# A change to a kernel

A Trainium2 kernel in raw Bass. Each change is traced through the code before it is run; then its result is given, and at the end why.

## The inputs

From the reference program:

~~~python
D_MODEL = 1024
BATCH = 1
SEQ = 2048
DEPTH = 1
DEC_BATCH = 8
DEC_SEQ = 16
PAST_LEN = 128
CHUNK = 64
D_CONV = 512
CONV_WIDTH = 31
D_SG = 512
SG_HEADS = 4
SG_HEAD_DIM = D_SG // SG_HEADS
SG_CHUNK = 128
D_MIX = D_CONV + D_SG
N_MEM = 256
X_HEADS = 4
X_HEAD_DIM = D_MODEL // X_HEADS
N_GROUPS = 4
EXPERTS_PER_GROUP = 8
N_EXPERTS = N_GROUPS * EXPERTS_PER_GROUP
TOP_K = 2
D_EXPERT = 512
MOE_BLOCK = 128
EPS = 1e-6
kernel_name = "hybrid_conv_sgmlp_memxattn_hmoe_stream_step"
~~~

The reference program's inputs, by name, type and shape:

~~~text
x_prompt: float32 [1, 2048, 1024]
x_sample: float32 [8, 16, 1024]
mem_prompt: float32 [1, 256, 1024]
state_conv: float32 [1, 8, 30, 512]
cache_mem_k: float32 [1, 8, 256, 4, 256]
cache_mem_v: float32 [1, 8, 256, 4, 256]
g_mix: float32 [1, 1024]
w_in: float32 [1, 1024, 2048]
conv_w: float32 [1, 31, 512]
conv_b: float32 [1, 512]
ln_conv_g: float32 [1, 512]
ln_conv_b: float32 [1, 512]
ln_v_g: float32 [1, 512]
ln_v_b: float32 [1, 512]
w_sg: float32 [1, 4, 128, 128]
b_sg: float32 [1, 4, 128]
w_out: float32 [1, 1024, 1024]
g_mem: float32 [1, 1024]
w_mk: float32 [1, 1024, 1024]
w_mv: float32 [1, 1024, 1024]
g_xattn: float32 [1, 1024]
w_xq: float32 [1, 1024, 1024]
w_xo: float32 [1, 1024, 1024]
g_ffn: float32 [1, 1024]
w_router_group: float32 [1, 1024, 4]
b_router_group: float32 [1, 4]
w_router_expert: float32 [1, 4, 1024, 8]
b_router_expert: float32 [1, 4, 8]
w_expert_gate: float32 [1, 32, 1024, 512]
w_expert_up: float32 [1, 32, 1024, 512]
w_expert_down: float32 [1, 32, 512, 1024]
g_final: float32 [1024]
~~~

## The kernel

This version passes the check below. Parts that the changes do not touch are left out, as marked.

~~~python
from contextlib import ExitStack, contextmanager
import numpy as np
import concourse.bass as bass
from concourse import mybir
F32 = mybir.dt.float32
I32 = mybir.dt.int32
U32 = mybir.dt.uint32
ALU = mybir.AluOpType
ACT = mybir.ActivationFunctionType
X = mybir.AxisListType.X
P = 128
D = 1024
KD = D // P
NT = 17
# ... lines 15 to 20 left out
HEADS, HD = 4, 256
NMEM = 256
SCALE = HD ** -0.5
NG, EPG, NE = 4, 8, 32
# ... lines 25 to 29 left out
LANES = 2
HALF = P // LANES
EPL = NE // LANES
# ... lines 33 to 36 left out
QUAD = 32
QUADS = P // QUAD
# ... lines 39 to 56 left out
def need(eng, sem, value):
    if isinstance(value, int) and value <= 0:
        return
    eng.wait_ge(sem, value)
# ... lines 61 to 69 left out
def build(nc, I, O):
# ... lines 71 to 86 left out
    with top:
        def alloc(stack):
            def sb(name, shape, dt=F32):
                return stack.enter_context(nc.sbuf_tensor(name, shape, dt))
            def pb(name, shape, dt=F32):
                return stack.enter_context(nc.psum_tensor(name, shape, dt))
            def sem(name):
                handle = stack.enter_context(nc.semaphore(name))
                if stack in stages:
                    stage_sems.append(handle)
                return handle
            return sb, pb, sem
        sb, _, sem = alloc(top)
        mixb_d = nc.dram_tensor("mixb_scratch", [NT, P, DC], F32, kind="Internal").ap()
# ... lines 101 to 106 stand in the diff
        mhalf = sb("mhalf", [P, 1])
        gcol = sb("gcol", [P, 3 * KD])
# ... lines 109 to 112 left out
        wr = sb("router_w", [P, KD, NG + NE])
        br = sb("router_b", [P, NG + NE])
        W = sb("W", [P, SLOTS * EXPERT_COLS])
# ... lines 116 to 118 left out
        w_xo = W[:, 8192:16384].rearrange("p (k n) -> p k n", k=KD)
# ... lines 120 to 123 left out
        spare = [W[:, 32768 + D * i:32768 + D * i + D] for i in range(4)]
# ... lines 125 to 136 left out
        wr_here = sem("wr_here")
# ... lines 138 to 157 left out
        def load_split(sp, dst, src, signal):
            for q in range(QUADS):
                r = slice(QUAD * q, QUAD * q + QUAD)
                c = slice(D // QUADS * q, D // QUADS * q + D // QUADS)
                sp.dma_start(dst[r, :].rearrange("r (b c) -> r b c", b=QUADS),
                             src[:, c].rearrange("(b r) c -> r b c", r=QUAD)).then_inc(signal, 16)
        def turn_split(dve, dst, src):
            return dve.transpose(dst.rearrange("p k (b r) -> p b k r", r=QUAD), src.rearrange("p (b a k) -> p b k a", b=QUADS, a=QUAD))
        def row(dram, t):
            return dram[bass.ds(t.v, 1), :, :].rearrange("a p d -> (a p) d")
        with one_stage() as st:
            sb, pb, sem = alloc(st)
            x_in = [spare[0]]
            xn = x_in[0]
# ... lines 172 to 211 left out
            pst = pb("a_pst", [P, 4, P])
# ... lines 213 to 229 left out
            with nc.Block() as block:
                @block.sync
                def _(sp):
# ... lines 233 to 257 left out
                    def load_win(bank):
                        c = COL[bank]
                        sp.dma_start(w_in[bank], I["w_in"][0][:, c:c + 512].rearrange(kview, p=P)).then_inc(win_here[bank], 16)
                    def setup():
# ... lines 262 to 267 left out
                        sp.dma_start(mem, I["mem_prompt"].rearrange("b (m p) d -> p (b m) d", p=P)).then_inc(S["mem_here"], 16)
                        sp.dma_start(gv, I["ln_v_g"].partition_broadcast(P).rearrange("p a d -> p (a d)")).then_inc(S["v_consts"], 16)
                        sp.dma_start(bv, I["ln_v_b"].partition_broadcast(P).rearrange("p a d -> p (a d)")).then_inc(S["v_consts"], 16)
                        sp.dma_start(sgw, I["w_sg"][0].rearrange("h i j -> i h j")).then_inc(S["sg_here"], 16)
                        sp.wait_ge(S["sgs_zero"], 1)
                        for q in range(SEQS):
                            r = slice(SLEN * q, SLEN * q + SLEN)
                            sp.dma_start(sgw_s[r, :, r], I["w_sg"][0][:, 0:SLEN, 0:SLEN].rearrange("h i j -> i h j")).then_inc(S["sg_here"], 16)
                        sp.dma_start(bsg[:], I["b_sg"][0].rearrange("h i -> i h"), allow_slow_non_contiguous=True).then_inc(S["small_here"], 16)
# ... lines 277 to 279 left out
                        sp.dma_start(prow[0:31, :], I["conv_w"][0]).then_inc(S["small_here"], 16)
                        sp.dma_start(prow[31:32, :], I["conv_b"]).then_inc(S["small_here"], 16)
                        sp.dma_start(prow[32:33, :], I["ln_conv_g"]).then_inc(S["small_here"], 16)
                        sp.dma_start(prow[33:34, :], I["ln_conv_b"]).then_inc(S["small_here"], 16)
                        sp.dma_start(hrow, I["state_conv"][0].rearrange("(a b) r c -> (b r) a c", a=2)).then_inc(S["small_here"], 16)
                        sp.dma_start(O["state_s"][:, 0:HIST - SLEN, :], I["state_conv"][0][:, SLEN:HIST, :]).then_inc(S["hist_out"], 16)
                        sp.wait_ge(S["table_set"], 7)
                        sp.dma_start(table_d.rearrange("(p q) a -> p (q a)", p=P), tabf.rearrange("p q a -> p (q a)")).then_inc(S["table_sent"], 16)
                        sp.dma_start(h3_d[0:P, :], zrow).then_inc(S["table_sent"], 16)
                        sp.dma_start(x2_d[0, :, :], zrow).then_inc(S["table_sent"], 16)
                    def step(s):
# ... lines 291 to 294 left out
                        if isinstance(s.v, int) and s.v == 2:
# ... lines 296 to 301 left out
                            sp.dma_start(w_out, I["w_out"][0].rearrange(kview, p=P)).then_inc(wout_here, 16)
                        if s.at(-3).exists():
                            load_b(s.at(-3))
# ... lines 305 to 313 stand in the diff
                        if s.v == NT:
                            sp.wait_ge(S["u_psum"], NT)
                            sp.dma_start(w_mv, I["w_mv"][0].rearrange(kview, p=P)).then_inc(wmv_here, 16)
# ... lines 317 to 328 left out
                        if s.v == NT + 2:
                            sp.wait_ge(S["kv_psum"], 4)
                            sp.dma_start(w_xq, I["w_xq"][0].rearrange("(p k) n -> p k n", p=P)).then_inc(wxq_here, 16)
# ... lines 332 to 341 left out
                    sp.wait_ge(wr_here, 16 * (NG + 3))
# ... lines 343 to 345 left out
                def _(pool):
                    pool.memset(ident[:], 0.0).then_inc(S["ident_set"], 1)
# ... lines 348 to 359 left out
                    def masks():
                        pool.wait_ge(S["sg_here"], 16 * (SEQS + 1))
                        for w in (sgw, sgw_s):
                            pool.affine_select(out=w, in_=w, compare_op=ALU.is_ge, fill=0.0, base=0,
                                               pattern=[[0, HEADS], [-1, P]], channel_multiplier=1).then_inc(S["sg_masked"], 1)
# ... lines 365 to 374 left out
                        pool.tensor_scalar(rs[:, t.par:t.par + 1], ss[:, t.par:t.par + 1], EPS, None, ALU.add).then_inc(S["eps"], 1)
                        pool.wait_ge(S["eps"], t.v + 1)
                        pool.tensor_tensor(rs[:, t.par:t.par + 1], rs[:, t.par:t.par + 1], mhalf[:], ALU.pow).then_inc(S["rstd"], 1)
# ... lines 378 to 414 left out
                def _(act):
# ... lines 416 to 419 left out
                    def keep_kv(n):
# ... lines 421 to 423 left out
                        act.activation((K if n < 4 else V)[:, m, c:c + 512], psz[2 + n % 2][:], ACT.Copy,
                                       scale=mrs[:, m, 1:2]).then_inc(S["kv_sbuf"], 1)
# ... lines 426 to 448 left out
                    def step(s):
# ... lines 450 to 470 left out
                        if t.exists():
                            act.wait_ge(S["ynmr"], t.v + 1)
                            act.wait_ge(S["squares"], min(s.v + 2, NT))
                            act.activation(yn, psy[:].rearrange("p c n -> p (c n)"), ACT.Identity, bias=yrs[:, 1:2],
                                           scale=yrs[:, 0:1]).then_inc(S["ynormed"], 1)
# ... lines 476 to 852 left out
        with one_stage() as st:
# ... lines 854 to 856 left out
            VT = sb("q_VT", [P, 8, NMEM])
# ... lines 858 to 860 left out
            pst = [pb(f"q_pst{i}", [P, 8, P]) for i in range(2)]
            psm = [pb(f"q_psm{i}", [P, D]) for i in range(2)]
            names = "x_here squares eps rstd normed t_psum t_done m_psum m_done".split()
            S = {n: sem("q_" + n) for n in names}
            with nc.Block() as block:
# ... lines 866 to 878 left out
                def _(pool):
                    pool.wait_ge(S["squares"], 1)
                    settle(pool)
                    pool.tensor_scalar(rs[:, 0:1], ss[:], EPS, None, ALU.add).then_inc(S["eps"], 1)
                    pool.wait_ge(S["eps"], 1)
                    pool.tensor_tensor(rs[:, 1:2], rs[:, 0:1], mhalf[:], ALU.pow).then_inc(S["rstd"], 1)
                @block.scalar
                def _(act):
                    act.wait_ge(S["x_here"], 16)
                    act.activation(h2T[:].rearrange("p k n -> p (k n)"), xs[:], ACT.Square, scale=1 / 32, accum_out=ss[:]).then_inc(S["squares"], 1)
                    act.wait_ge(S["rstd"], 1)
                    act.wait_ge(S["squares"], 1)
                    act.activation(h2T[:], xs[:].rearrange("p (j k) -> p k j", k=KD),
                                   ACT.Copy, scale=rs[:, 1:2]).then_inc(S["normed"], 1)
                    def keep_b(j, c):
                        act.wait_ge(S["m_psum"], j + 1)
                        act.activation(B[:, c, :], psm[j % 2][:], ACT.Copy).then_inc(S["m_done"], 1)
                    def keep_a(j, h, half):
                        act.wait_ge(S["m_psum"], j + 1)
                        for d in range(4):
                            k = 4 * half + d
                            last = act.activation(A[:, k, NMEM * h:NMEM * h + NMEM], psm[j % 2][:, NMEM * d:NMEM * d + NMEM], ACT.Copy,
                                                  scale=gx[:, k:k + 1])
# ... lines 902 to 908 left out
                def _(dve):
                    for m in range(2):
                        dve.wait_ge(S["t_psum"], m + 1)
                        dve.tensor_copy(VT[:, :, P * m:P * m + P], pst[m][:]).then_inc(S["t_done"], 1)
                    for c in range(8):
# ... lines 914 to 916 left out
                        dve.tensor_copy(wxqT[c % 4][:], pst[c % 2][:].rearrange("p k n -> p (k n)")).then_inc(S["t_done"], 1)
                    dve.wait_ge(S["t_psum"], 11)
                    dve.wait_ge(gx_here, 16)
                    dve.tensor_tensor(h2T[:], pst[0][:], gx[:].unsqueeze(2).to_broadcast([P, KD, P]), ALU.mult).then_inc(S["t_done"], 1)
                    dve.wait_ge(S["t_psum"], 12)
                    dve.tensor_copy(qT[:], pst[1][:]).then_inc(S["t_done"], 1)
                @block.tensor
                def _(pe):
                    def turn_v(m):
                        for c in range(8):
                            last = pe.transpose(pst[m][:, c, :], V[:, m, P * c:P * c + P], ident[:])
                        last.then_inc(S["t_psum"], 1)
                    def turn_w(c):
                        pe.wait_ge(S["t_done"], c + 1)
                        for d in range(KD):
                            last = pe.transpose(pst[c % 2][:, d, :], w_xq[:, d, P * c:P * c + P], ident[:])
                        last.then_inc(S["t_psum"], 1)
# ... lines 934 to 944 stand in the diff
                        pe.wait_ge(S["t_done"], 2 * h + 4)
                        for d in range(4):
                            r = slice(P * (4 * half + d), P * (4 * half + d) + P)
                            for k in range(2):
                                last = pe.matmul(psm[j % 2][:, NMEM * d:NMEM * d + NMEM], wxqT[(2 * h + k) % 4][:, r], KT[:, 2 * h + k, :],
# ... lines 950 to 956 left out
                    for h in range(HEADS):
# ... lines 958 to 993 left out
        with one_stage() as st:
# ... lines 995 to 999 left out
            prob = sb("s_prob", [P, HEADS, NMEM])
# ... lines 1001 to 1013 left out
            with nc.Block() as block:
# ... lines 1015 to 1038 left out
                def _(act):
# ... lines 1040 to 1049 left out
                    for h in range(HEADS):
                        last = act.activation(prob[:, h, :], pss[:, h, :], ACT.Exp, bias=nb[:, h:h + 1], scale=SCALE,
                                              accum_out=sm[:, h:h + 1])
# ... lines 1053 to 1077 left out
                    dve.tensor_tensor(prob[:], prob[:], rc[:].unsqueeze(2).to_broadcast([P, HEADS, NMEM]), ALU.mult).then_inc(S["prob_done"], 1)
                    dve.wait_ge(S["pT_psum"], 1)
                    spread(dve.tensor_copy, psa[:], 1, "pT_done")
# ... lines 1081 to 1083 left out
                def _(pe):
# ... lines 1085 to 1122 left out
                    pe.wait_ge(S["prob_done"], 1)
# ... lines 1124 to 1127 left out
                    pe.wait_ge(S["pT_done"], 4)
                    values(0)
                    values(1).then_inc(S["o_psum"], 1)
                    pe.wait_ge(S["o_done"], 2)
                    for c in range(8):
                        last = pe.transpose(psb[:, c, :], o_tok[:, P * c:P * c + P], ident[:])
                    last.then_inc(S["oT_psum"], 1)
        def load_part(eng, e, base, n, r):
            name, k, here = (("w_expert_gate", KD, gate_here), ("w_expert_up", KD, up_here), ("w_expert_down", KE, down_here))[n]
            need(eng, here, 16 * r)
            if not isinstance(r, int):
                settle(eng)
            dst = W[:, base + 4096 * n:base + 4096 * n + 4096] if isinstance(base, int) else W[:, bass.ds(base + 4096 * n, 4096)]
            eng.dma_start(dst.rearrange("p (k n) -> p k n", k=k),
                          I[name][0][bass.ds(e, 1), :, :].rearrange("a (k p) n -> p (a k) n", p=P)).then_inc(here, 16)
        with one_stage() as st:
            sb, pb, sem = alloc(st)
            x1r = [sb(f"r_x1r{i}", [P, D]) for i in range(2)]
# ... lines 1146 to 1153 stand in the diff
            ss1 = sb("r_ss1", [P, 1])
            rs1 = sb("r_rs1", [P, 2])
            mx = sb("r_mx", [P, HEADS])
            nb = sb("r_nb", [P, HEADS])
            sm = sb("r_sm", [P, HEADS])
            rc = sb("r_rc", [P, HEADS])
# ... lines 1160 to 1162 left out
            iota4 = sb("r_iota4", [P, NG])
# ... lines 1164 to 1171 left out
            gif = sb("r_gif", [P, 2])
# ... lines 1173 to 1192 left out
            pst = pb("r_pst", [P, KD, P])
# ... lines 1194 to 1228 left out
            hT = x1r[0][:, 0:KE * P].rearrange("p (k n) -> p k n", k=KE)
            yb = x2
            gl = gf
            junk_f = x1r[0][:, 512:1024]
            zb = h3
            small = wr[:].rearrange("p k n -> p (k n)")
# ... lines 1235 to 1240 left out
            sample = h3T[:].rearrange("p k n -> p (k n)")
            psg = pss[:, 0:2, :].rearrange("p h n -> p (h n)")
            psu = pss[:, 2:4, :].rearrange("p h n -> p (h n)")
            psp = psk[:].rearrange("p (j n) -> p j n", j=4)
            psh = psr[:].rearrange("p (j n) -> p j n", j=4)
# ... lines 1246 to 1252 stand in the diff
            x1n_here = [sem(f"r_x1n_here{i}") for i in range(2)]
# ... lines 1254 to 1259 stand in the diff
                     "hT_lo hT_hi").split()
            T = {n: sem("e_" + n) for n in e_names}
            F = {n: sem("f_" + n) for n in "gl_here squares summed rstd scaled oidx added sidx sample_here sample_square sample_sum sample_rstd sample_done sample_out ending_rows ending_scaled".split()}
# ... lines 1263 to 1285 left out
            with nc.Block() as block:
                @block.sync
                def _(sp):
                    def load_n(i):
                        need(sp, S["h2T_done"], i - 3)
                        load_split(sp, x1n[i % 2], x1_d[ORDER[i], :, :], x1n_here[i % 2])
                    def load_r(i):
                        need(sp, S["x2_done"], i - 1)
                        sp.dma_start(x1r[i % 2][:], x1_d[ORDER[i], :, :]).then_inc(x1r_here[i % 2], 16)
                    def store_x2(i):
                        sp.wait_ge(S["x2_done"], i + 1)
                        sp.dma_start(x2_d[i + 1, :, :], x2[i % 2][:]).then_inc(x2_out[i % 2], 16)
# ... lines 1298 to 1325 stand in the diff
                    sp.dma_start(gl[:], I["g_final"].rearrange("(a d) -> a d", a=1).partition_broadcast(P).rearrange("p a d -> p (a d)")).then_inc(F["gl_here"], 16)
                    sp.wait_ge(T["loads_known"], 1)
                    with sp.Fori(0, NE - 3) as g:
# ... lines 1329 to 1334 left out
                        load_part(sp, e, base, 0, r)
                        sp.wait_ge(T["up_done"], free)
                        settle(sp)
                        load_part(sp, e, base, 1, r)
                        sp.wait_ge(T["down_done"], free)
                        settle(sp)
                        load_part(sp, e, base, 2, r)
# ... lines 1342 to 1345 left out
                    sp.wait_ge(S["r_psum"], NT)
# ... lines 1347 to 1353 left out
                def _(pool):
                    pool.iota(iota4[:], [[1, NG]], base=0, channel_multiplier=0, allow_small_or_imprecise_dtypes=True).then_inc(S["iotas"], 1)
# ... lines 1356 to 1360 left out
                    for lane in range(LANES):
                        pool.iota(first_row[:, lane:lane + 1], [[0, 1]], base=EPL * REG * lane, channel_multiplier=HALF, allow_small_or_imprecise_dtypes=True).then_inc(S["lists"], 1)
                        pool.memset(last_row[:, lane:lane + 1], float(EPL * REG * (lane + 1) - HALF)).then_inc(S["lists"], 1)
                    pool.memset(zero[:], 0.0).then_inc(S["lists"], 1)
                    pool.iota(prio[:, 0:2], [[HALF + 1, 2]], base=HALF - P, channel_multiplier=0, allow_small_or_imprecise_dtypes=True).then_inc(S["lists"], 1)
                    pool.iota(prio[:, 2:EPL], [[1, EPL - 2]], base=4 * HALF - P + 2, channel_multiplier=0, allow_small_or_imprecise_dtypes=True).then_inc(S["lists"], 1)
                    pool.memset(prio[:, EPL:EPL + 1], float(EPL - P)).then_inc(S["lists"], 1)
                    pool.iota(prio[:, EPL + 1:NE], [[1, EPL - 1]], base=3 * HALF - P + EPL + 1, channel_multiplier=0, allow_small_or_imprecise_dtypes=True).then_inc(S["lists"], 1)
                    pool.memset(load[:, 1, 0:1], 1.0).then_inc(S["lists"], 1)
                    pool.iota(load[:, 2, :], [[1, NE]], base=0, channel_multiplier=0, allow_small_or_imprecise_dtypes=True).then_inc(S["lists"], 1)
                    pool.iota(load[:, 3, 0:EPL], [[0, EPL // 2], [EXPERT_COLS, 2]], base=EXPERT_COLS, channel_multiplier=0, allow_small_or_imprecise_dtypes=True).then_inc(S["lists"], 1)
                    pool.memset(load[:, 3, EPL:NE], 0.0).then_inc(S["lists"], 1)
                    pool.iota(slot_base[:], [[0, EPL // 2], [EXPERT_COLS, 2]], base=EXPERT_COLS, channel_multiplier=0).then_inc(S["lists"], 1)
                    pool.iota(place_f[:, 0, :], [[0, 2]], base=PT * P, channel_multiplier=1, allow_small_or_imprecise_dtypes=True).then_inc(S["iotas"], 1)
                    pool.iota(place_f[:, 1:NT, :], [[P, PT], [0, 2]], base=0, channel_multiplier=1, allow_small_or_imprecise_dtypes=True).then_inc(S["iotas"], 1)
                    def rms1(i):
                        pool.wait_ge(S["squares1"], i)
                        need(pool, S["exp_done"], i - 1)
                        settle(pool)
                        pool.tensor_scalar(rs1[:, 0:1], ss1[:], EPS, SCALE ** -2, ALU.add, ALU.mult).then_inc(S["eps1"], 1)
# ... lines 1381 to 1386 left out
                        pool.tensor_scalar(rs[:, 0:1], ss[:, 0:1], EPS, None, ALU.add).then_inc(S["eps"], 1)
                        pool.wait_ge(S["eps"], i + 1)
                        pool.tensor_tensor(rs[:, 1:2], rs[:, 0:1], mhalf[:], ALU.pow).then_inc(S["rstd"], 1)
# ... lines 1390 to 1426 left out
                    def rstd(t):
                        pool.wait_ge(F["summed"], t.v + 1)
                        settle(pool)
                        pool.tensor_tensor(frs[:, t.par:t.par + 1], fsum[:, t.par:t.par + 1], mhalf[:], ALU.pow).then_inc(F["rstd"], 1)
# ... lines 1431 to 1462 left out
                    for i in range(2):
                        pool.wait_ge(scattered[i], 32 * (9 - i))
                        pool.wait_ge(h3_out[i], 16 * (9 - i))
# ... lines 1466 to 1476 left out
                    def work(t, j=-LAST):
# ... lines 1478 to 1501 left out
                        rstd(t)
# ... lines 1503 to 1514 left out
                def _(act):
                    act.dma_start(gf[:], I["g_ffn"].partition_broadcast(P).rearrange("p a d -> p (a d)")).then_inc(S["consts"], 16)
                    def square1(i):
# ... lines 1518 to 1535 stand in the diff
                        last.then_inc(S["exp_done"], 1)
                    def square2(i):
                        act.wait_ge(S["x2_done"], i + 1)
                        need(act, S["rstd"], i)
                        need(act, S["squares"], i)
                        act.activation(junk, x2[i % 2][:], ACT.Square, scale=1 / 32, accum_out=ss[:, 0:1]).then_inc(S["squares"], 1)
                    def gate_exps(i):
                        act.wait_ge(S["ngm"], i + 1)
                        need(act, S["gate2"], i)
                        act.activation(eg[:], lg8[:, 0:NG], ACT.Exp, bias=ngm[:], accum_out=gsum[:]).then_inc(S["gexp"], 1)
# ... lines 1546 to 1557 stand in the diff
                            square2(s - 1)
                        if 0 <= s - 2 < NT - 3:
                            gate_exps(s - 2)
                    pT_out(NT - 1)
                    gate_exps(NT - 3)
                    h3T_out(NT - 2)
                    square2(NT - 1)
                    gate_exps(NT - 2)
                    h3T_out(NT - 1)
# ... lines 1567 to 1570 left out
                    def hT_out(t):
                        act.wait_ge(T["h_turned"], 2 * t.v + 1)
                        act.wait_ge(T["down_done"], t.v + 1)
                        act.activation(hT[:, 0:2, :], psh[:, 0:2, :], ACT.Copy).then_inc(T["hT_lo"], 1)
                    def xT_out(t):
                        act.wait_ge(T["x_turned"], 2 * t.v + 1)
                        need(act, T["up_done"], t.v)
                        act.activation(xT[t.par][:, 0:4, :], pst[:, 0:4, :], ACT.Copy).then_inc(T["xT_done"], 1)
                    gate_exps(NT - 1)
                    act.wait_ge(S["x2_done"], NT - 1)
                    silu(fixed(0))
                    act.wait_ge(S["x2_done"], NT)
                    act.wait_ge(T["h_turned"], 2)
                    for m in range(2):
                        act.activation(hT[:, 2 * m:2 * m + 2, :], psh[:, 2 * m:2 * m + 2, :], ACT.Copy).then_inc(T["hT_hi" if m else "hT_lo"], 1)
                    act.wait_ge(S["s_psum"], NT - 1)
                    xT_out(fixed(1))
                    def squares(t):
                        for m in range(2):
# ... lines 1590 to 1595 left out
                            act.activation(junk_f, yb[t.par][:, 512 * m:512 * m + 512], ACT.Square, scale=1 / 32,
                                           accum_out=fss[:, t.par, m:m + 1]).then_inc(F["squares"], 1)
                    act.wait_ge(S["r_psum"], NT)
                    squares(fixed(0))
                    pairs = count_pairs(act)
                    def work(t, j=-LAST):
# ... lines 1602 to 1605 left out
                        else:
                            act.wait_ge(T["xT_done"], 4 * (pairs + 2))
                            settle(act)
                            act.wait_ge(F["sample_here"], 16)
                            act.activation(pst[:].rearrange("p k n -> p (k n)"), sample, ACT.Square, scale=1 / 32,
                                           accum_out=fss[:, 2, 0:1]).then_inc(F["sample_square"], 1)
                        squares(t)
                    expert_steps(act, pairs, work)
                @block.vector
                def _(dve):
# ... lines 1616 to 1620 left out
                        ins.then_inc(S[name], 1)
                    def h2T_out(i):
# ... lines 1623 to 1628 stand in the diff
                        dve.tensor_reduce(mx[:], pss[:], X, ALU.max).then_inc(S["max_done"], 1)
                        dve.wait_ge(S["max_done"], i)
# ... lines 1631 to 1634 left out
                        need(dve, S["prob_done"], i - 1)
                        dve.reciprocal(rc[:], sm[:]).then_inc(S["rc_done"], 1)
                        dve.wait_ge(S["rc_done"], i)
                        dve.tensor_tensor(prob[:], prob[:], rc[:].unsqueeze(2).to_broadcast([P, HEADS, NMEM]), ALU.mult).then_inc(S["prob_done"], 1)
                    def add_x2(i):
                        dve.wait_ge(S["o_psum"], i + 1)
                        dve.wait_ge(x1r_here[i % 2], 16 * (i // 2 + 1))
                        need(dve, x2_out[i % 2], 16 * (i // 2))
                        dve.tensor_tensor(x2[i % 2][:], psx[:], x1r[i % 2][:], ALU.add).then_inc(S["x2_done"], 1)
# ... lines 1644 to 1650 stand in the diff
                        n, t, par = i + 1, ORDER[i], i % 2
                        dve.wait_ge(S["r_psum"], n)
                        need(dve, S["gexp"], i)
                        put(dve.tensor_tensor(lg8[:, 0:NG], psr[:, 0:NG], br[:, 0:NG], ALU.add), "lg_done")
                        put(dve.tensor_tensor(le[:], psr[:, NG:NG + NE], br[:, NG:NG + NE], ALU.add), "lg_done")
                        dve.wait_ge(S["lg_done"], 2 * n)
                        settle(dve)
                        put(dve.max(gm8[:], lg8[:]), "gmax")
                        dve.wait_ge(S["gmax"], n)
                        put(dve.tensor_scalar(ngm[:], gm8[:, 0:1], -1.0, None, ALU.mult), "ngm")
                        put(dve.max_index(gi8[:], gm8[:], lg8[:]), "gidx")
                        dve.wait_ge(S["gidx"], n)
                        put(dve.tensor_copy(gif[:, 0:1], gi8[:, 0:1]), "gif")
                        dve.wait_ge(S["gif"], 2 * i + 1)
                        put(dve.tensor_scalar(goh[:], iota4[:], gif[:, 0:1], None, ALU.is_equal), "goh")
                        put(dve.tensor_scalar(gif[:, 1:2], gif[:, 0:1], float(EPG), None, ALU.mult), "gif")
# ... lines 1667 to 1681 left out
                        dve.wait_ge(S["gif"], 2 * i + 2)
# ... lines 1683 to 1688 left out
                        dve.wait_ge(S["gexp"], n)
# ... lines 1690 to 1728 left out
                    def xT_out(t):
                        dve.wait_ge(T["x_turned"], 2 * t.v + 2)
                        need(dve, T["up_done"], t.v)
                        dve.tensor_copy(xT[t.par][:, 4:8, :], pst[:, 4:8, :]).then_inc(T["xT_done"], 1)
# ... lines 1733 to 1760 left out
                    def scale(t, done="scaled"):
                        dve.wait_ge(F["squares"], 2 * t.v + 2)
                        dve.tensor_scalar(fsum[:, t.par:t.par + 1], fss[:, t.par, 0:1], fss[:, t.par, 1:2], EPS, ALU.add, ALU.add).then_inc(F["summed"], 1)
                        dve.wait_ge(F["rstd"], t.v + 1)
# ... lines 1765 to 1767 left out
                    def pad_early():
# ... lines 1769 to 1772 left out
                        dve.tensor_tensor(total[0:1, 0:NE:EPL], total[0:1, 0:NE:EPL], pad[:], ALU.subtract).then_inc(S["padded"], 1)
                    def xT_early():
                        dve.wait_ge(S["s_psum"], NT - 2)
                        dve.wait_ge(T["x_turned"], 2)
                        for m in range(2):
                            dve.tensor_copy(xT[0][:, 4 * m:4 * m + 4, :], pst[:, 4 * m:4 * m + 4, :]).then_inc(T["xT_done"], 1)
# ... lines 1779 to 1784 stand in the diff
                            rows(fixed(0))
                        if s == NT - 1:
# ... lines 1787 to 1823 left out
                    dve.wait_ge(T["turned"], 1)
                    dve.tensor_copy(steps_row[:, 0:2, :], psp[0:1, 0:2, 0:NS]).then_inc(T["slots_known"], 1)
                    dve.wait_ge(S["x2_done"], NT - 1)
# ... lines 1827 to 1833 left out
                    dve.tensor_scalar(tab[:, 2:3], passed[:, 0, 0:1], float(EPL - 1), None, ALU.min).then_inc(T["listed"], 1)
                    dve.tensor_scalar(tab[:, 3:4], wanted[:], 16.0, None, ALU.mult).then_inc(T["listed"], 1)
                    dve.wait_ge(T["turned"], 2)
                    dve.tensor_copy(steps_row[:, 2:4, :], psp[0:1, 2:4, 0:NS]).then_inc(T["steps_known"], 1)
                    then(dve.tensor_tensor(diag[:], load[0:NE, :, :], ident[0:NE, 0:NE].unsqueeze(1).to_broadcast([NE, 4, NE]), ALU.mult))
# ... lines 1839 to 1845 left out
                    dve.tensor_copy(loads_row[:], psk[0:1, 0:3 * NE].rearrange("p (a e) -> p a e", a=3)).then_inc(T["loads_known"], 1)
                    tokens(fixed(2))
# ... lines 1848 to 1854 stand in the diff
                    pairs = count_pairs(dve)
                    def sample_rows(t):
# ... lines 1857 to 1866 left out
                    def work(t, j=-LAST):
# ... lines 1868 to 1879 left out
                        scale(t, "scaled" if j < LAST - 1 else "ending_scaled")
                    expert_steps(dve, pairs, work)
                @block.tensor
# ... lines 1883 to 1892 stand in the diff
                            need(pe, S["h2T_done"], i - 1)
                            need(pe, S["exp_done"], i - 1)
                        for k in range(KD):
                            last = pe.matmul(pss[:, 2 * n:2 * n + 2, :].rearrange("p h n -> p (h n)"), h2T[i % 2][:, k, :],
                                             A[:, k, 512 * n:512 * n + 512], start=(k == 0), stop=(k == KD - 1))
                        if n == 1:
# ... lines 1899 to 1921 stand in the diff
                        last.then_inc(S["r_psum"], 1)
                    def ranks(i):
# ... lines 1924 to 1932 left out
                    def turn_x(t, ks):
                        if ks[0] == 0:
                            pe.wait_ge(x_here[t.par], 16 * (t.half + 1))
                            need(pe, T["xT_done"], 2 * t.v)
                        for k in ks:
                            last = pe.transpose(pst[:, k, :], xg[t.par][:, P * k:P * k + P], ident[:])
# ... lines 1939 to 1955 left out
                    def work(t, j=-LAST):
                        base, wanted = second if isinstance(t.v, int) and t.v == 1 else weights(t)
                        pe.wait_ge(gate_here, wanted)
                        pe.wait_ge(T["xT_done"], 2 * t.v + 2)
# ... lines 1960 to 2003 left out
                    def turn_h_early():
                        pe.wait_ge(S["lg_done"], 2 * NT)
# ... lines 2006 to 2010 left out
                    def down_early():
                        pe.wait_ge(down_here, 32)
                        pe.wait_ge(S["x2_done"], NT)
# ... lines 2014 to 2022 left out
                    def turn_plan(m):
                        pe.wait_ge(T["listed"], 2 * m + 1)
                        for j in range(2):
                            last = pe.transpose(psp[0:1, 2 * m + j, :], tab[:, 2 * m + j:2 * m + j + 1], ident[:])
                        last.then_inc(T["turned"], 1)
                    pe.sem_inc(T["gate_done"], 1)
# ... lines 2029 to 2036 stand in the diff
                            pe.matmul(psk[:, 64:64 + NE], ones[:], total[:], start=True, stop=True).then_inc(S["pad_psum"], 1)
# ... lines 2038 to 2051 stand in the diff
                        if 0 <= s - 2 < NT:
                            logits(s - 2)
                    turn_p(NT - 1)
                    residual(NT - 1, 0)
                    ranks(NT - 3)
                    turn_h3(NT - 2)
# ... lines 2058 to 2060 left out
                    turn_h3(NT - 1)
# ... lines 2062 to 2094 left out
def kernel(**inputs):
# ... lines 2096 to 2098 left out
    arrays, I, O = {}, {}, {}
    for name in _INS:
        a = np.ascontiguousarray(inputs[name])
        arrays[f"in_{name}"] = a
        I[name] = nc.dram_tensor(f"in_{name}", a.shape, mybir.dt.from_np(a.dtype), kind="ExternalInput").ap()
    for name, shape in _OUTS.items():
        O[name] = nc.dram_tensor(f"out_{name}", shape, F32, kind="ExternalOutput").ap()
# ... lines 2106 to 2110 left out
~~~

## The check

Each version is built for the chip and then run in the instruction-level simulator with its race detector on. The run must end, and the outputs must be finite and agree with the reference within bounds. A version can fail by a data race, a semaphore race, a deadlock, NaN or inf, wrong values, a read of memory that it has not written, or a refusal by the build. The simulator fills memory that was never written with NaN and refuses most reads of bytes that still belong to an earlier tile.

## Change 1, to the kernel above

~~~diff
--- before.py
+++ after.py
@@ -101,6 +101,7 @@
         x1_d = nc.dram_tensor("x1_scratch", [NT, P, D], F32, kind="Internal").ap()
         x2_d = nc.dram_tensor("x2_scratch", [NT + 1, P, D], F32, kind="Internal").ap()
         h3_d = nc.dram_tensor("h3_scratch", [TOK + P, D], F32, kind="Internal").ap()
+        prob_d = nc.dram_tensor("prob_scratch", [P, D], F32, kind="Internal").ap()
         table_d = nc.dram_tensor("table_scratch", [NE * REG, 3], F32, kind="Internal").ap()
         ident = sb("ident", [P, P])
         ones = sb("ones", [P, P])
@@ -305,9 +306,9 @@
                         if s.v == 5:
                             sp.dma_start(br[:, 0:NG], I["b_router_group"].partition_broadcast(P).rearrange("p a d -> p (a d)")).then_inc(wr_here, 16)
                             sp.dma_start(br[:, NG:NG + NE], I["b_router_expert"].partition_broadcast(P).rearrange("p a g e -> p (a g e)")).then_inc(wr_here, 16)
-                            sp.dma_start(wr[:, :, 0:NG], I["w_router_group"][0].rearrange("(k p) g -> p k g", p=P)).then_inc(wr_here, 16)
+                            sp.dma_start(wr[:, :, 0:NG], I["w_router_group"][0].rearrange("(p k) g -> p k g", p=P)).then_inc(wr_here, 16)
                             for g in range(NG):
-                                sp.dma_start(wr[:, :, NG + EPG * g:NG + EPG * g + EPG], I["w_router_expert"][0, g].rearrange("(k p) e -> p k e", p=P)).then_inc(wr_here, 16)
+                                sp.dma_start(wr[:, :, NG + EPG * g:NG + EPG * g + EPG], I["w_router_expert"][0, g].rearrange("(p k) e -> p k e", p=P)).then_inc(wr_here, 16)
                         if s.v == PT:
                             sp.wait_ge(S["val_psum"], NT)
                             sp.dma_start(w_mk, I["w_mk"][0].rearrange(kview, p=P)).then_inc(wmk_here, 16)
@@ -934,11 +935,12 @@
                     def fold_b(j, c):
                         need(pe, S["m_done"], j - 1)
                         pe.wait_ge(S["t_done"], 2)
-                        h, m = c // 2, c % 2
                         for n in range(2):
                             for k in range(2):
-                                last = pe.matmul(psm[j % 2][:, 512 * n:512 * n + 512], VT[:, 2 * h + k, P * m:P * m + P],
-                                                 w_xo[:, 2 * h + k, 512 * n:512 * n + 512], start=(k == 0), stop=(k == 1))
+                                for h in range(HEADS):
+                                    last = pe.matmul(psm[j % 2][QUAD * h:QUAD * h + QUAD, 512 * n:512 * n + 512],
+                                                     VT[:, 2 * h + k, c:NMEM:KD], w_xo[:, 2 * h + k, 512 * n:512 * n + 512],
+                                                     tile_position=(0, QUAD * h), start=(k == 0), stop=(k == 1))
                         last.then_inc(S["m_psum"], 1)
                     def fold_a(j, h, half):
                         need(pe, S["m_done"], j - 1)
@@ -1146,8 +1148,9 @@
             x2 = [sb(f"r_x2{i}", [P, D]) for i in range(2)]
             h3 = [sb(f"r_h3{i}", [P, D]) for i in range(2)]
             h3T = sb("r_h3T", [P, KD, P])
+            h3s = sb("r_h3s", [P, D])
             gf = sb("r_gffn", [P, D])
-            xn = spare[0]
+            probs = spare[0]
             prob = spare[1].rearrange("p (h n) -> p h n", h=HEADS)
             pT = spare[2].rearrange("p (c n) -> p c n", c=8)
             junk = spare[3]
@@ -1246,7 +1249,7 @@
             psh_hi = psu[:, 256:512].rearrange("p (j n) -> p j n", j=2)
             ups = [psu[:, 0:256], psk[:, 0:256]]
             names = ("consts iotas squares1 eps1 rstd1 h2T_done s_psum max_done nb_done exp_done rc_done prob_done "
-                     "p_turned pT_done o_psum x2_done squares eps rstd h3_done turned h3T_done r_psum lg_done gmax gidx gif gexp "
+                     "p_turned pT_done pT_last h3T_last prob_out o_psum x2_done squares eps rstd h3_done turned h3T_done r_psum lg_done gmax gidx gif gexp "
                      "goh lsel le8 v8 i8 i2f ef oh picked gexp2 den gate1 gate2 rank_psum rk rank slotf slot total_done ngm "
                      "nv1 pads rank2 sooner lists pad_psum pad_size padded").split()
             S = {n: sem("r_" + n) for n in names}
@@ -1254,6 +1257,8 @@
             x1r_here = [sem(f"r_x1r_here{i}") for i in range(2)]
             x2_out = [sem(f"r_x2_out{i}") for i in range(2)]
             h3_out = [sem(f"r_h3_out{i}") for i in range(2)]
+            probs_here = sem("r_probs_here")
+            h3s_here = sem("r_h3s_here")
             scattered = [sem(f"r_scattered{i}") for i in range(2)]
             e_names = ("counted listed turned placed sorted link steps_known slots_known loads_known count_known "
                      "token_done stoken_done x_turned xT_done gate_done up_half up_done down_done y_half silu_done h_done h_turned "
@@ -1298,28 +1303,43 @@
                     def store_h3(i):
                         sp.wait_ge(S["h3_done"], i + 1)
                         sp.dma_start(h3_d[P * i + P:P * i + 2 * P, :], h3[i % 2][:]).then_inc(h3_out[i % 2], 16)
+                    def split_prob(i):
+                        sp.wait_ge(S["prob_done"], i)
+                        need(sp, probs_here, 16 * QUADS * (i - 1))
+                        sp.dma_start(prob_d, prob.rearrange("p h n -> p (h n)")).then_inc(S["prob_out"], 16)
+                        sp.wait_ge(S["prob_out"], 16 * i)
+                        need(sp, S["pT_done"], i - 1)
+                        load_split(sp, probs, prob_d, probs_here)
+                    def split_h3(i):
+                        sp.wait_ge(h3_out[i % 2], 16 * (i // 2 + 1))
+                        need(sp, S["h3T_done"], i)
+                        load_split(sp, h3s, h3_d[P * i + P:P * i + 2 * P, :], h3s_here)
                     load_r(0)
                     load_r(1)
                     load_part(sp, EPL, 0, 0, 0)
                     for s in range(NT + 1):
                         if s + 3 < NT:
                             load_n(s + 3)
-                        if s == 2:
-                            load_part(sp, EPL, 0, 1, 0)
-                            load_part(sp, EPL, 0, 2, 0)
+                        if 1 <= s < NT - 1:
+                            split_prob(s)
+                        if s in (2, 3):
+                            load_part(sp, EPL, 0, s - 1, 0)
                         if s >= 1:
                             if s + 1 < NT:
                                 load_r(s + 1)
                             store_x2(s - 1)
                             store_h3(s - 1)
+                        if 0 <= s - 1 < NT - 2:
+                            split_h3(s - 1)
                         if s == NT - 1:
                             sp.wait_ge(S["s_psum"], NT - 1)
                             for n in range(3):
                                 load_part(sp, 0, EXPERT_COLS, n, 1)
                     sp.wait_ge(S["o_psum"], NT)
                     sp.wait_ge(S["squares"], NT)
-                    sp.wait_ge(S["squares1"], NT - 1)
-                    sp.wait_ge(S["p_turned"], NT - 1)
+                    sp.wait_ge(S["pT_done"], NT - 2)
+                    sp.wait_ge(S["p_turned"], 1)
+                    sp.wait_ge(S["prob_out"], 16 * (NT - 2))
                     for n in range(3):
                         load_part(sp, 1, 2 * EXPERT_COLS, n, 2)
                     sp.wait_ge(S["h3_done"], NT)
@@ -1518,18 +1538,18 @@
                         act.wait_ge(x1r_here[i % 2], 16 * (i // 2 + 1))
                         need(act, S["rstd1"], i - 1)
                         need(act, S["squares1"], i - 1)
-                        act.activation(xn, x1r[i % 2][:], ACT.Square, scale=1 / 32, accum_out=ss1[:]).then_inc(S["squares1"], 1)
+                        act.activation(pst[:].rearrange("p k n -> p (k n)"), x1r[i % 2][:], ACT.Square, scale=1 / 32, accum_out=ss1[:]).then_inc(S["squares1"], 1)
                     def pT_out(i):
-                        act.wait_ge(S["p_turned"], i)
+                        act.wait_ge(S["p_turned"], 1)
                         need(act, S["o_psum"], i)
-                        act.activation(pT, pst[:], ACT.Copy).then_inc(S["pT_done"], 1)
+                        act.activation(pT, pst[:], ACT.Copy).then_inc(S["pT_last"], 1)
                     def h3T_out(i):
-                        act.wait_ge(S["turned"], i + 1)
+                        act.wait_ge(S["turned"], i - (NT - 3))
                         need(act, S["r_psum"], i)
-                        act.activation(h3T[:], pst[:], ACT.Copy).then_inc(S["h3T_done"], 1)
+                        act.activation(h3T[:], pst[:], ACT.Copy).then_inc(S["h3T_last"], 1)
                     def exps(i):
                         act.wait_ge(S["nb_done"], i)
-                        need(act, S["p_turned"], i - 1)
+                        need(act, S["prob_out"], 16 * (i - 1))
                         for h in range(HEADS):
                             last = act.activation(prob[:, h, :], pss[:, h, :], ACT.Exp, bias=nb[:, h:h + 1], scale=rs1[:, 1:2],
                                                   accum_out=sm[:, h:h + 1])
@@ -1546,12 +1566,8 @@
                         act.wait_ge(S["nv1"], i + 1)
                         act.activation(e2[:], v8[:, 1:2], ACT.Exp, bias=nv1[:]).then_inc(S["gexp2"], 1)
                     for s in range(NT):
-                        if 1 <= s - 1 < NT:
-                            pT_out(s - 1)
                         if 1 <= s < NT:
                             square1(s)
-                        if 0 <= s - 2 < NT:
-                            h3T_out(s - 2)
                         if 1 <= s < NT:
                             exps(s)
                         if 0 <= s - 1 < NT:
@@ -1623,6 +1639,14 @@
                         need(dve, x1n_here[i % 2], 16 * QUADS * ((i - 1) // 2))
                         need(dve, S["s_psum"], i - 2)
                         turn_split(dve, h2T[i % 2][:], x1n[i % 2][:]).then_inc(S["h2T_done"], 1)
+                    def pT_out(i):
+                        dve.wait_ge(probs_here, 16 * QUADS * i)
+                        need(dve, S["o_psum"], i)
+                        turn_split(dve, pT, probs).then_inc(S["pT_done"], 1)
+                    def h3T_out(i):
+                        dve.wait_ge(h3s_here, 16 * QUADS * (i + 1))
+                        need(dve, S["r_psum"], i)
+                        turn_split(dve, h3T[:], h3s[:]).then_inc(S["h3T_done"], 1)
                     def softmax(i):
                         dve.wait_ge(S["s_psum"], i)
                         need(dve, S["nb_done"], i - 1)
@@ -1644,7 +1668,6 @@
                     def make_h3(i):
                         dve.wait_ge(S["rstd"], i + 1)
                         need(dve, h3_out[i % 2], 16 * (i // 2))
-                        need(dve, S["turned"], i - 1)
                         dve.scalar_tensor_tensor(out=h3[i % 2][:], in0=x2[i % 2][:], scalar=rs[:, 1:2], in1=gf[:],
                                                  op0=ALU.mult, op1=ALU.mult).then_inc(S["h3_done"], 1)
                     def route(i):
@@ -1779,6 +1802,10 @@
                     for s in range(NT):
                         if 1 <= s and s + 1 < NT:
                             h2T_out(s + 1)
+                        if 1 <= s - 1 < NT - 1:
+                            pT_out(s - 1)
+                        if 0 <= s - 2 < NT - 2:
+                            h3T_out(s - 2)
                         if s == EARLY + 4:
                             pad_early()
                             tokens(fixed(0))
@@ -1848,7 +1875,7 @@
                     dve.wait_ge(S["s_psum"], NT - 1)
                     xT_out(fixed(1))
                     dve.wait_ge(F["gl_here"], 16)
-                    dve.wait_ge(S["turned"], NT)
+                    dve.wait_ge(S["turned"], 2)
                     for i in range(2):
                         dve.wait_ge(h3_out[i], 16 * (9 - i))
                     scale(fixed(0))
@@ -1883,10 +1910,9 @@
                 def _(pe):
                     def turn_p(i):
                         pe.wait_ge(S["prob_done"], i)
-                        need(pe, S["h3T_done"], i - 1)
-                        for h in range(HEADS):
-                            for m in range(2):
-                                last = pe.transpose(pst[:, 2 * h + m, :], prob[:, h, P * m:P * m + P], ident[:])
+                        pe.wait_ge(T["xT_done"], 2)
+                        for k in range(KD):
+                            last = pe.transpose(pst[:, k, :], prob.rearrange("p h (j k) -> p k (h j)", k=KD)[:, k, :], ident[:])
                         last.then_inc(S["p_turned"], 1)
                     def scores(i, n):
                         if n == 0:
@@ -1899,23 +1925,27 @@
                             last.then_inc(S["s_psum"], 1)
                     def turn_h3(i):
                         pe.wait_ge(S["h3_done"], i + 1)
-                        need(pe, S["pT_done"], min(i + 1, NT - 1))
-                        if i == NT - 3:
-                            pe.wait_ge(T["xT_done"], 2)
+                        pe.wait_ge(S["pT_last" if i == NT - 2 else "h3T_last"], 1)
                         for k in range(KD):
-                            last = pe.transpose(pst[:, k, :], h3[i % 2][:, P * k:P * k + P], ident[:])
+                            last = pe.transpose(pst[:, k, :], h3[i % 2][:].rearrange("p (j k) -> p k j", k=KD)[:, k, :], ident[:])
                         last.then_inc(S["turned"], 1)
                     def residual(i, n):
                         if n == 0:
                             need(pe, S["x2_done"], i)
-                            need(pe, S["pT_done"], i)
+                            if i < NT - 1:
+                                need(pe, S["pT_done"], i)
+                            else:
+                                pe.wait_ge(S["pT_last"], 1)
                         for c in range(8):
                             last = pe.matmul(psx[:, 512 * n:512 * n + 512], (pT if i else qT)[:, c, :],
                                              (B if i else w_xo)[:, c, 512 * n:512 * n + 512], start=(c == 0), stop=(c == 7))
                         if n == 1:
                             last.then_inc(S["o_psum"], 1)
                     def logits(i):
-                        pe.wait_ge(S["h3T_done"], i + 1)
+                        if i < NT - 2:
+                            pe.wait_ge(S["h3T_done"], i + 1)
+                        else:
+                            pe.wait_ge(S["h3T_last"], i - (NT - 3))
                         need(pe, S["lg_done"], 2 * i)
                         for k in range(KD):
                             last = pe.matmul(psr[:, 0:NG + NE], h3T[:, k, :], wr[:, k, :], start=(k == 0), stop=(k == KD - 1))
@@ -2029,8 +2059,6 @@
                     pe.sem_inc(T["up_done"], 1)
                     pe.sem_inc(T["down_done"], 1)
                     for s in range(NT):
-                        if 1 <= s - 1 < NT:
-                            turn_p(s - 1)
                         if s == EARLY + 4:
                             pe.wait_ge(S["total_done"], EARLY + 1)
                             pe.wait_ge(S["rk"], EARLY + 1)
@@ -2038,14 +2066,12 @@
                         if 1 <= s < NT:
                             scores(s, 0)
                             if s + 1 == NT:
-                                pe.wait_ge(S["pT_done"], NT - 2)
+                                pe.wait_ge(S["squares1"], NT - 1)
                                 turn_x(fixed(0), (0, 1, 2, 3))
                                 turn_x(fixed(0), (4, 5, 6, 7))
                             scores(s, 1)
                         if 0 <= s - 3 < NT:
                             ranks(s - 3)
-                        if 0 <= s - 2 < NT:
-                            turn_h3(s - 2)
                         if 0 <= s - 1 < NT:
                             residual(s - 1, 0)
                             residual(s - 1, 1)
~~~

### Trace

1. Hunks in diff order.
   - `prob_d`: new DRAM scratch [128, 1024].
   - `wr` loads: `(k p)` becomes `(p k)`.
   - `fold_b`: four M=32 matmuls per (n, k) into `psm` quadrants, with `VT[:, 2h+k, c:NMEM:KD]`.
   - `h3s` added (4096 B per partition); `xn` becomes `probs` on `spare[0]`.
   - Semaphores `pT_last`, `h3T_last`, `prob_out`, `probs_here`, `h3s_here`.
   - SP: `split_prob`, `split_h3`, down weights moved to s=3, new waits before slot 2 loads.
   - ACT: `square1` writes `pst`; `pT_out`/`h3T_out` only for the last tiles.
   - DVE: `pT_out`, `h3T_out`; `make_h3` loses its `turned` wait; `turned` NT becomes 2.
   - PE: `turn_p`, `turn_h3` only at the tail; waits changed in `residual`, `logits`, `turn_x`.

2. Layout of the split path. `load_split` puts src[32b+r, 256q+c] at dst[32q+r, 256b+c]. `turn_split` transposes 32x32 blocks: dst[32q+a, k, 32b+r] = src[32q+r, 256b+8a+k], which is the original [32b+r, 256q+8a+k]. With p = 32q+a, the feature is 8p+k. Does `wr` match? `"(p k) g -> p k g"` with p=128 places row 8p+k at [p, k]. The expert router loads do the same. The tail `turn_h3` takes `"p (j k) -> p k j"`[:, k, :], feature 8j+k on partition j. All three agree.

3. Probabilities. Flat column 8p+k is head p//32, memory slot 8(p%32)+k. Is B in that order? `fold_b` writes partitions 32h..32h+31 from `VT[:, 2h+k, c:256:8]`, that is slots c+8j, j=0..31. So B[32h+j, c] belongs to head h, slot 8j+c, equal to pT's row. `turn_p` uses `"p h (j k) -> p k (h j)"`: strides 256 for h (count 4) and 8 for j (count 32); 256 = 32*8, so they merge to a step of 8, count 128. Same order. Residual 0 still uses `qT` with `w_xo`, untouched.

4. Legality of the four-quadrant fold. K=128, M=32, N=512 fp32: one bank. Position (0, 32h) equals the output start partition. Does one head's start wipe another's partial? The order is n, k, h: four starts at k=0, four accumulations at k=1. The Trainium skill (PSUM) gives the zero region as the bank times the quadrants written, so each head owns its bits. It also says different column tiles may access one bank on disjoint partitions; only different row tiles may not, and all have row 0. The last matmul carries `m_psum`, and matmuls complete in program order. `t_done` >= 2 covers both halves of VT.

5. `prob` cycle, i=1. SP waits `prob_done` 1, stores `prob_d`, waits `prob_out` 16, loads four pieces to `probs`, reaching `probs_here` 64. DVE `pT_out(1)` at s=2 waits 64. i=8: SP waits `probs_here` 448 before overwriting `prob_d`, then `prob_out` 128, then `pT_done` 7 before overwriting `probs`. i=15 (s=15 is the last, `s < NT - 1`): `prob_out` 240, `probs_here` 960, `pT_done` reaches 15. `exps(16)` waits `prob_out` 240, so ACT does not write under the DMA. Each batch is complete before the next is issued, so no partial counts mix.

6. `pT` writes: DVE `pT_out(i)` needs `o_psum` i, so residual i-1 has read it. ACT `pT_out(16)` needs `o_psum` 16; residual 15 waited `pT_done` 15. Ordered. Residual 16 waits `pT_last` 1.

7. `h3` cycle. `split_h3(i)` runs for i=0..14. It waits `h3_out[i%2]` at 16(i//2+1), so the rows have landed in DRAM, then `h3T_done` i for the reuse of `h3s`. DVE `h3T_out(i)` waits 64(i+1), and `r_psum` i for the previous `h3T` reader. i=14 runs at s=16: 960, with SP having issued at s=15. `h3T_done` ends at 15; `logits(14)` waits 15. `logits(15)` and `logits(16)` wait `h3T_last` 1 and 2. ACT's copies wait `turned` 1 and 2, and `r_psum` 15 and 16.

8. Removed `need(dve, S["turned"], i - 1)`. Does PE still read an `h3` that is rewritten? PE reads only `h3[1]` for 15 and `h3[0]` for 16; no later `make_h3` exists. The reuse as `zb` is behind `turned` >= 2, which is also the total number of increments.

9. `pst`. ACT writes it in `square1` 1..16. The squares are 1024 fp32, all of `pst`, and nobody reads them. Successive writes are ordered by `squares1` i-1. PE's first use is `turn_x(0)` at s=16, after `squares1` 16. Then DVE reads it: `xT_done` 2, which `turn_p(16)` awaits. ACT copies: `pT_last`; `turn_h3(15)` waits 1; its copy gives `h3T_last` 1, awaited by `turn_h3(16)`. Is the second `turn_x(1)` behind `h3T_last` 2? Its place among lines 2058 to 2094 is left out, but `logits(16)` carries that wait on PE. A bank conflict between ACT squares and PE does not arise before s=16.

10. Cycle search at a middle step s=8.
   - DVE: `h2T_out(9)`, `pT_out(7)` (SP step 7), `h3T_out(6)` (SP step 7), then softmax 8, `add_x2(7)`, `make_h3(7)`.
   - SP step 7, before `split_h3(6)`: `load_n(10)` needs `h2T_done` 7; by the count in `scores`, `h2T_out(2)` gives 1, so 7 is `h2T_out(8)`, DVE step 7. `split_prob(7)` needs softmax 7 and `pT_done` 6, both step 7. `load_r(8)` needs `x2_done` 7, DVE step 7.
   - PE: scores 8, then residual 7 on `pT_done` 7, then logits 6 on `h3T_done` 7. DVE gives both before it blocks on PE step 8.
   - `pad_early` follows both new DVE calls, which need only `o_psum` and `r_psum` from earlier PE steps.

   No back edge is found.

11. Step 16 and tail. `turn_x(0)` needs `squares1` 16; ACT `square1(16)` waits `rstd1` 15 and a load only, not the second half of the scores. `turn_p(16)` needs `prob_done` 16 and `xT_done` 2; the exact place of `xT_early` is left out, but its printed waits, `s_psum` 15 and `x_turned` 2, are met by PE before `turn_p`.

12. Slot 2 loads overwrite all four spares. `probs`: `pT_done` 15. `prob`: `prob_out` 240 and `p_turned` 1. `pT`: `o_psum` 17. `junk`: `squares` 17. Complete. The down part at s=3 lands on W[8192:12288], formerly `w_xo`; SP has passed `load_r(2)` with `x2_done` 1, so residual 0 has read it.

13. `x1r` reuse still goes through `x2_done`: square1, exps, `prob_done`, `prob_out`, `probs_here`, `pT_done`, residual, `add_x2` form a chain. `h3s` adds 4096 B. The total cannot be formed from the printed lines, because many allocations are left out. Five extra semaphores are also added to lists that are only partly printed.

14. Weighing. Layouts agree on three sides, every printed counter reaches its target, and each reused buffer has a guard. The riskiest new access is ACT's square into `pst`, closed by `pe.wait_ge(S["squares1"], NT - 1)`; next is `prob_d` reuse, closed by `need(sp, probs_here, 16 * QUADS * (i - 1))`. Remaining doubt lies in SBUF space and in unprinted waits on the counters whose totals shrank. The forecast is a pass.

Verdict before the run: it passes the check (chance of passing: 79 in 100).

### Result

The version passed the check. It also gave the right result on a Trainium2 chip.

## Why change 1 passed

A near version failed with a data race:

~~~text
PsumBankConflict: PSUM bank conflict (core 0): Activation WRITE(r_pst) and the earlier PE WRITE(r_pst) both use PSUM bank 0, partitions 0-31, and nothing orders them: the earlier instruction is PE instruction #2656 and engine Activation is only synchronized with PE instructions through #2644.
Prior Instruction I-13107 :  PE Matmult out=[dt.float32@r_pst_set+384:[[1024, 128], [1, 128]]] in=[dt.float32@ident_set:[[128, 128], [1, 128]], dt.float32@r_x1n0_set+384:[[1024, 128], [1, 128]]] start_tensor_calc=True stop_tensor_calc=True is_transpose=True tile_size=(128, 128) tile_position=(0, 0)  update:S[e_x_turned]++1
[cut]
~~~

From that version to this one:

~~~diff
--- before.py
+++ after.py
@@ -2067,4 +2067,5 @@
                             scores(s, 0)
                             if s + 1 == NT:
+                                pe.wait_ge(S["squares1"], NT - 1)
                                 turn_x(fixed(0), (0, 1, 2, 3))
                                 turn_x(fixed(0), (4, 5, 6, 7))
~~~

The easiest place to break is `pst`. The change makes ACT's `square1` write its unread squares over all 1024 columns of `r_pst`, where `turn_x(fixed(0), ...)` lets PE transpose at s = 16. The old guard, `pe.wait_ge(S["pT_done"], NT - 2)`, does not cover `square1(16)`, and `pT_done` now comes from DVE.

`pe.wait_ge(S["squares1"], NT - 1)` replaces it. `square1` runs for 1 to 16, so a count of 16 means the last scratch write is complete before the first transpose.

The near version lacks exactly this line. Its message pairs an Activation write of `r_pst` with an earlier PE transpose at `r_pst_set+384`, reading `r_x1n0_set+384` and incrementing `e_x_turned`. That is k = 3 of the first `turn_x` half, in bank 0. The ACT instruction is not named; it is likely `square1(16)`, as PE work through #2644 was all ACT had synchronized with.

The deciding rule, that two engines need an order on one PSUM bank and partitions, comes from the message. The Trainium skill's PSUM page agrees, by bank and 32-partition quadrant, and calls it a hardware error.

Afterwards, `turn_p` waits `xT_done` 2, and the tail copies alternate through `pT_last`, `turned` and `h3T_last`.

The trace in hindsight. Step 9 decided it: it found the ACT scratch write into `pst` and its closing wait, and step 14 ranked it riskiest. One slip: step 11 says `square1(16)` "waits `rstd1` 15 and a load only"; it also waits `squares1` 15 through `need(act, S["squares1"], i - 1)`, which creates no cycle. The other counts recompute: `probs_here` 448 and 960, `prob_out` 128 and 240, `h3T_done` 15, five added semaphores, 4096 B. Step 9's second `turn_x(1)`, step 11's place of `xT_early` and step 13's space total rested on left-out lines. The pass settles the space doubt, and that the build and the simulator found no deadlock or race there; the chip run separately gave the right result.

To carry over. When a PSUM tile gains a throwaway write from another engine, check that the next user of its banks waits on that engine's last such write. Recheck any old wait whose semaphore the change moved to a different engine.
